# A change to a kernel

A Trainium2 kernel in Tile. Each change is traced through the code before it is run; then its result is given, and at the end why.

## The inputs

From the reference program:

~~~python
D_MODEL = 1024
BATCH = 1
SEQ = 256
DEPTH = 2
GRID_W = 64
CTX_LEN = 256
N_MIXERS = 2
N_ATTN_LAYERS = (DEPTH + N_MIXERS - 1) // N_MIXERS
N_RET_LAYERS = DEPTH // N_MIXERS
HEAD_DIM = 64
N_HEADS = D_MODEL // HEAD_DIM
N_KV_HEADS = N_HEADS // 4
GQA_GROUP = N_HEADS // N_KV_HEADS
WINDOW = 128
ATTN_BLOCK = 128
ATTN_PROJ = (N_HEADS + 2 * N_KV_HEADS) * HEAD_DIM
RET_HEADS = D_MODEL // 256
RET_QK_DIM = D_MODEL // RET_HEADS
RET_V_DIM = 2 * D_MODEL // RET_HEADS
RET_VWIDTH = 2 * D_MODEL
RET_CHUNK = 128
RET_PROJ = 2 * D_MODEL + 2 * RET_VWIDTH
D_FF = -(-8 * D_MODEL // (3 * 256)) * 256
ROPE_BASE = 10000.0
EPS = 1e-6
NEG_INF = -1e30
CHUNK = 64
WIN_CHUNKS = WINDOW // CHUNK
BAND = (WIN_CHUNKS + 1) * CHUNK
ATTN_WIDTH = D_MODEL // 2
N_Q_HEADS = ATTN_WIDTH // HEAD_DIM
N_KV_HEADS_2 = N_Q_HEADS // 4
KV_WIDTH = N_KV_HEADS_2 * HEAD_DIM
LRU_WIDTH = D_MODEL
LRU_BLOCKS = 16
LRU_BLOCK = LRU_WIDTH // LRU_BLOCKS
CONV_WIDTH = 4
LRU_C = 8.0
N_MEM = 256
def setup_inputs(seed=0):
    out = dict(first_inputs(seed))
    for name, value in second_inputs(seed + 1).items():
        if name != "x":
            out[name + "_2"] = value
    return out
def setup_inputs(seed=0):
    import zlib
    import numpy as np
    out = dict(_drawn_inputs(seed))
    spreads = {}
    factors = {'norm1_g': 6.348,
     'norm2_g': 5.336,
     'attn_q_norm': 8.0,
     'attn_k_norm': 8.0,
     'attn_sink': 8.0,
     'ret_gn_g': 8.0,
     'gate_bias_2': 3.754,
     'attn_sinks_2': 200.0,
     'lru_ba_2': 64.0,
     'lru_bx_2': 200.0,
     'mem_norm_2': 8.0,
     'ffn1_norm_2': 8.0,
     'w_attn_out_2': 12.498,
     'conv_w_2': 7.709,
     'conv_b_2': 64.0,
     'lru_wa_2': 8.0,
     'lru_wx_2': 24.435,
     'lru_lambda_2': 8.0,
     'ffn2_norm_2': 8.0,
     'w_lru_out_2': 2.852}
    for name, (base, spread) in spreads.items():
        noise = np.random.default_rng([zlib.crc32(name.encode()), seed]).standard_normal(out[name].shape)
        drawn = base * np.exp(spread * noise) if base else spread * noise
        out[name] = jnp.asarray(drawn.astype(out[name].dtype))
    for name, factor in factors.items():
        out[name] = (out[name] * factor).astype(out[name].dtype)
    return out
~~~

## The kernel

This version passes the check below. Parts that the changes do not touch are left out, as marked.

~~~python
from contextlib import ExitStack
import numpy as np
import concourse.bass as bass
import concourse.tile as tile
from concourse import mybir
F32 = mybir.dt.float32
F32R = mybir.dt.float32r
BF16 = mybir.dt.bfloat16
AF = mybir.ActivationFunctionType
ALU = mybir.AluOpType
AX = mybir.AxisListType
PSUM = bass.MemoryType.PSUM
D = 1024
KC = 8
# ... lines 15 to 25 left out
MIX_EARLY_G = 4
# ... lines 27 to 108 left out
    row = (np.arange(n) // 64).astype(np.float32)
    col = (np.arange(n) % 64).astype(np.float32)
    return row[:, None] * inv, col[:, None] * inv
def _const_tables():
    c = {}
    c["ident"] = np.eye(128, dtype=np.float32)
    ar, ac = _rope_ang(T, 64)
    d = np.arange(128) % 64
    ang = np.where((d < 32)[:, None], ar.T[d % 16], ac.T[d % 16])
    c["cos0"] = np.cos(ang).astype(np.float32)
    c["sin0"] = np.sin(ang).astype(np.float32)
    rot = np.zeros((128, 128), np.float32)
    for b in range(0, 128, 32):
        for j in range(16):
            rot[b + 16 + j, b + j] = -1.0
            rot[b + j, b + 16 + j] = 1.0
    c["rot"] = rot
    sel = np.zeros((128, 8, 32), np.float32)
    for ch in range(8):
        sel[:64, ch, 2 * ch] = 1.0
        sel[64:, ch, 2 * ch + 1] = 1.0
    c["sel"] = sel.reshape(128, 256)
    r = np.arange(128)
    m0 = np.where(r[None, :] <= r[:, None], 0.0, NEG)
    m1 = np.where(r[None, :] >= r[:, None], 0.0, NEG)
    c["wmask"] = np.concatenate([m0, m1], 1).astype(np.float32)
    ar, ac = _rope_ang(T, 256)
    ang = np.concatenate([ar.T, ac.T], 0)
    c["cos1"] = np.cos(ang).astype(np.float32)
    c["sin1"] = np.sin(ang).astype(np.float32)
    n = np.arange(T)
    c["rdist"] = np.concatenate([n[None, :] - r[:, None], n[None, :] - r[:, None] - 128], 1).astype(np.float32)
    w0 = np.where((r[None, :] // 64) <= (r[:, None] // 64), -np.abs(r[:, None] - r[None, :]).astype(np.float64), NEG)
    q1 = r + 128
    kc, qc = n[None, :] // 64, q1[:, None] // 64
    w1 = np.where((kc <= qc) & (kc >= qc - 2), -np.abs(q1[:, None] - n[None, :]).astype(np.float64), NEG)
    c["alibi"] = np.concatenate([w0, w1], 1).astype(np.float32)
    return c
CONST = _const_tables()
CONST_COMMON = ["ident"]
CONST_A = ["cos0", "sin0", "rot", "sel", "wmask"]
CONST_R = ["cos1", "sin1", "rdist"]
CONST_M = ["alibi"]
def _const_pack(names):
    return np.ascontiguousarray(np.concatenate([CONST[n] for n in names], 1))
def _const_at(names):
    at, o = {}, 0
    for n in names:
        at[n] = (o, CONST[n].shape[1])
        o += CONST[n].shape[1]
    return at, o
# ... lines 160 to 166 stand in the diff
    for m in range(8):
        if m >= MIX_EARLY_G:
            for b in range(3):
                o.append(("w_in", [(k, g0 + 8 * b + m) for k in range(KC)]))
        o.append(("w_attn_out", [(k, m) for k in range(4)]))
        o.append(("w_mem_out", [(k, m) for k in range(4)]))
        o.append(("w_lru_out", [(k, m) for k in range(8)]))
    o.append(("w_out", _order_proj(KC, G_OUT)))
    return o
def _prepare(inp):
    f = {k: np.asarray(v) for k, v in inp.items()}
    a = {}
    def fm(x):
        return np.ascontiguousarray(x.T.reshape(KC, 128, T).transpose(1, 0, 2)).reshape(128, KC * T)
    a["xT"] = fm(f["x"][0])
    a["cT"] = fm(f["ctx"][0])
    a["memT"] = fm(f["mem_2"][0])
    aw = f["ada_w"].reshape(2, 8, 128, 3, 16, 4, 32).transpose(0, 3, 1, 2, 5, 4, 6)
    a["ada"] = np.ascontiguousarray(aw).reshape(48, 128, 2048)
    qkv = f["attn_w_qkv"][0]
    wq = _cols_by_heads(qkv[:, :1024], HP, 64)
    wkv = qkv[:, 1024:]
    a["qkv"] = _tiles([
        (np.ascontiguousarray(wkv[:, :256]), _order_proj(KC, G_QKV_K)),
        (wq, _order_proj(KC, G_PAIR8)),
        (np.ascontiguousarray(wkv[:, 256:]), _order_proj(KC, G_QKV_K)),
    ])
    wo = f["attn_w_o"][0].reshape(16, 64, D)[HP].reshape(D, D)
    a["wo"] = _tiles([(wo, _order_proj(KC, G_WO))])
    w_in, w_out = f["ffn_w_in"], f["ffn_w_out"]
    a["ffn0"] = _tiles([
        (w_in[0], _order_ffn(G_FFN_H[0])), (w_out[0], [(k, m) for m in range(8) for k in range(11)]),
        (w_in[0], _order_ffn(G_FFN_H[1])), (w_out[0], [(k + 11, m) for k, m in _order_proj(11, G_DOWN_XC)]),
    ])
    down = [(k, m) for m in range(8) for k in range(NF)]
    a["ffn1"] = _tiles([(w_in[1], _order_ffn(G_FFN)), (w_out[1], down)])
    rw = f["ret_w_qkvg"][0]
    perm = np.concatenate([np.arange(0, 64), np.arange(128, 192), np.arange(64, 128), np.arange(192, 256)])
    rq = np.ascontiguousarray(rw[:, :1024].reshape(D, 4, 256)[:, :, perm].reshape(D, 1024))
    rk = np.ascontiguousarray(rw[:, 1024:2048].reshape(D, 4, 256)[:, :, perm].reshape(D, 1024))
    rv = np.ascontiguousarray(rw[:, 2048:4096])
    rg = np.ascontiguousarray(rw[:, 4096:])
    parts = []
    for h in range(4):
        parts.append((rq, _order_proj(KC, [[2 * h, 2 * h + 1]])))
        parts.append((rk, _order_proj(KC, [[2 * h, 2 * h + 1]])))
        parts.append((rv, _order_proj(KC, [[4 * h, 4 * h + 1], [4 * h + 2, 4 * h + 3]])))
        parts.append((rg, _order_proj(KC, [[4 * h, 4 * h + 1], [4 * h + 2, 4 * h + 3]])))
    a["ret"] = _tiles(parts)
    a["reto"] = _tiles([(f["ret_w_o"][0], _order_proj(16, G_RET_OUT))])
    for l in range(2):
# ... lines 218 to 266 left out
class _Kernel:
# ... lines 268 to 273 left out
    def split(self, hi, lo, src):
        self.nc.scalar.copy(hi, src)
        self.nc.vector.tensor_tensor(out=lo, in0=src, in1=hi.bitcast(F32), op=ALU.subtract)
    def mm3(self, ps, w, x, start, stop):
        nc = self.nc
        nc.tensor.matmul(ps, lhsT=w[0], rhs=x[0], start=start, stop=False)
        nc.tensor.matmul(ps, lhsT=w[0], rhs=x[1], start=False, stop=False)
        nc.tensor.matmul(ps, lhsT=w[1], rhs=x[0], start=False, stop=stop)
# ... lines 282 to 317 left out
    def rstd_steps(self, acc, inv_n, out):
        rs = self.rstd_rs(acc, inv_n)
        yield
        out.append(self.rstd_bc(rs))
        yield
# ... lines 323 to 327 left out
    def run(self):
        tc, nc, A = self.tc, self.nc, self.A
        with ExitStack() as es:
# ... lines 331 to 335 left out
            self.p_hl = P("hl", 4)
# ... lines 337 to 352 left out
            self.hh = base.tile([128, KC, 512], F32R, name="hh")
            self.hl = base.tile([128, KC, 512], F32R, name="hl_")
            self.kvd = [self.p_dram.tile([128, 2048], F32, name=f"kvd{l}") for l in range(2)]
            with ExitStack() as e1:
                self.p_b1 = e1.enter_context(tc.tile_pool(name="b1", bufs=1))
# ... lines 358 to 363 left out
    def ada_steps(self, l, groups, pool=None):
        nc = self.nc
        for g in groups:
            ps = self.pp()
            for k in range(KC):
# ... lines 369 to 374 left out
                if k < KC - 1:
                    yield
            self.ada_done(l, g, ps, 2)
            yield
    def ada_steps_v(self, l, pool):
        nc = self.nc
        for g in range(3):
            n = 2 if g == 0 else 1
            acc = [pool.tile([128, 2048], F32, name="ada_acc", tag=f"ada_acc{s}") for s in range(n)]
            for k in range(KC):
# ... lines 385 to 395 left out
                if k < KC - 1:
                    yield
# ... lines 398 to 403 left out
            yield
# ... lines 405 to 435 left out
    def norm_mod(self, l, which, s, acc):
        rs = self.rstd_rs(acc, 1.0 / D)
        yield
# ... lines 439 to 441 left out
        for k in range(KC):
            self.modulated(k, self.hh[:, k, o], self.hl[:, k, o], src[:, k], bc, G[:, k:k + 1], sh[:, k:k + 1])
        yield
    def hx(self, k):
        return self.hh[:, k, 0:256], self.hl[:, k, 0:256]
    def hxc(self, k):
        return self.hh[:, k], self.hl[:, k]
    def proj(self, ws, groups, nk, rhs, n, evac, each=None):
        per = 512 // n
        for gi, grp in enumerate(groups):
            nb = (len(grp) + per - 1) // per
            banks = [self.pp() for _ in range(nb)]
            ps = [banks[i // per][:, n * (i % per):n * (i % per) + n] for i in range(len(grp))]
            for k in range(nk):
                x = rhs(k)
                for i in range(len(grp)):
                    first = i % per == 0
                    last = i % per == per - 1 or i == len(grp) - 1
                    self.mm3(ps[i], ws.next(), x, k == 0 and first, k == nk - 1 and last)
                if each is not None:
                    each(gi, k)
            evac(grp, ps, banks)
    def proj_xc(self, ws, grp, nk, rhs, evac):
        tiles = [[ws.next() for _ in grp] for _ in range(nk)]
        for s in range(2):
            banks = [self.pp() for _ in range((len(grp) + 1) // 2)]
            ps = [banks[i // 2][:, 256 * (i % 2):256 * (i % 2) + 256] for i in range(len(grp))]
            for k in range(nk):
                x = tuple(v[:, 256 * s:256 * s + 256] for v in rhs(k))
                for i in range(len(grp)):
                    last = i % 2 == 1 or i == len(grp) - 1
                    self.mm3(ps[i], tiles[k][i], x, k == 0 and i % 2 == 0, k == nk - 1 and last)
            evac(s, grp, ps)
    def block1(self):
        nc, A = self.nc, self.A
        b1 = self.p_b1
# ... lines 478 to 480 left out
        cact = self.cact = b1.tile([128, KC, 32], F32, name="cact")
# ... lines 482 to 484 left out
        self.units = b1.tile([128, 2, 32], F32, name="units")
# ... lines 486 to 488 left out
        self.ada = [[b1.tile([128, 48], F32, name=f"ada{l}{s}") for s in range(2)] for l in range(2)]
# ... lines 490 to 513 left out
        ws = self.stream("ffn1")
# ... lines 515 to 518 left out
    def start(self, pool):
# ... lines 520 to 525 left out
        mhl = [pool.tile([128, KC, T], F32R, name=f"m{n}") for n in "hl"]
        kv = pool.tile([128, 2048], F32, name="kv")
        mk = [self.memkv(pool, M, *mhl, kv, l) for l in range(2)]
        for _ in range(2):
            next(mk[0])
# ... lines 531 to 533 left out
        for s, src in enumerate((self.X, self.C)):
# ... lines 535 to 537 left out
            for _ in range(2):
                next(ada0)
                if s == 0:
                    next(mk[0])
        for _ in range(3):
            next(ada0)
            next(mk[1])
# ... lines 545 to 549 left out
        for k in range(KC):
            for s in range(2):
                o = slice(256 * s, 256 * s + 256)
                hi, lo, x = self.hh[:, k, o], self.hl[:, k, o], xn[:, k, o]
# ... lines 554 to 558 left out
    def memkv(self, pool, M, mh, ml, kv, l):
# ... lines 560 to 564 left out
        ws = self.stream(f"memkv_{l}", 2 if l == 0 else 1)
# ... lines 566 to 575 left out
        for grp in ([0, 1], [2, 3]):
            self.proj(ws, [grp], KC, lambda k: (mh[:, k], ml[:, k]), 256, ev, norm if grp[0] == 0 else None)
            yield
        banks = [self.pp(), self.pp()]
        for k in range(KC):
            wh, wl = ws.next(4)
# ... lines 582 to 586 left out
            if k == 3:
                yield
# ... lines 589 to 591 left out
        yield
# ... lines 593 to 604 left out
    def attention0(self, pool):
# ... lines 606 to 614 left out
        ws = self.stream("qkv")
# ... lines 616 to 622 left out
        ada_each = lambda gi, k: next(ada, None) if k % 4 == 2 else None
# ... lines 624 to 677 left out
        self.proj(ws, G_QKV_K, KC, self.hxc, 512, ev_k, ada_each)
# ... lines 679 to 688 left out
        self.proj(ws, G_PAIR8, KC, self.hxc, 512, ev_q, ada_each)
# ... lines 690 to 759 left out
        def finish(c):
# ... lines 761 to 784 left out
            self.split(self.hh[:, c], self.hl[:, c], o)
        def values():
            banks = [self.pp(), self.pp()]
            for k in range(KC):
                wh, wl = ws.next(2)
                for t in range(4):
                    ps = banks[t // 2][:, 256 * (t % 2):256 * (t % 2) + 256]
                    s = slice(128 * t, 128 * t + 128)
                    nc.tensor.matmul(ps, lhsT=self.hh[:, k, s], rhs=wh, start=k == 0 and t % 2 == 0, stop=False)
                    nc.tensor.matmul(ps, lhsT=self.hh[:, k, s], rhs=wl, start=False, stop=False)
                    nc.tensor.matmul(ps, lhsT=self.hl[:, k, s], rhs=wh, start=False, stop=k == KC - 1 and t % 2 == 1)
# ... lines 796 to 809 left out
        self.out_xc(self.stream("wo"), G_WO, KC, self.hxc, g, lambda gi, k: next(ada, None) if k % 3 == 2 else None)
# ... lines 811 to 827 left out
    def out_xc(self, ws, groups, nk, rhs, g, each=None):
# ... lines 829 to 831 left out
        self.proj(ws, groups[:-1], nk, rhs, 512, ev, each)
        self.proj_xc(ws, groups[-1], nk, rhs, ev_xc)
    def ffn0(self, pool, ada1, norm_c):
        nc = self.nc
        ws = self.stream("ffn0")
        g = [self.ada_p(0, s, 5) for s in range(2)]
        for half in range(2):
            th = pool.tile([128, 11, 512], F32R, name="th", tag="th")
            tl = pool.tile([128, 11, 512], F32R, name="tl", tag="tl")
            for grp in G_FFN_H[half]:
                if len(grp) == 2:
                    tiles = [[ws.next() for _ in range(4)] for _ in range(KC)]
                    for s in range(2):
                        banks = [self.pp() for _ in grp]
                        for k in range(KC):
                            x = tuple(v[:, 256 * s:256 * s + 256] for v in self.hxc(k))
                            for i in range(4):
                                self.mm3(banks[i // 2][:, 256 * (i % 2):256 * (i % 2) + 256], tiles[k][i], x,
                                         k == 0 and i % 2 == 0, k == KC - 1 and i % 2 == 1)
                            if s == 0 and k in (2, 4):
                                next(norm_c)
                        for i, m in enumerate(grp):
# ... lines 854 to 859 left out
                            self.split(th[:, m, o], tl[:, m, o], h)
                    continue
                banks = [[self.pp(), self.pp()] for _ in grp]
                for k in range(KC):
                    x = self.hxc(k)
                    for i in range(len(grp)):
                        for u in range(2):
                            self.mm3(banks[i][u], ws.next(), x, k == 0, k == KC - 1)
                    if k == 2:
                        next(ada1, None)
                for i, m in enumerate(grp):
# ... lines 871 to 875 left out
                    self.split(th[:, m], tl[:, m], h)
            rhs = lambda k: (th[:, k], tl[:, k])
            if half == 0:
                self.proj(ws, G_DOWN, 11, rhs, 512, self.resid2(g, False)[0],
                          lambda gi, k: next(ada1, None) if k == 4 else None)
# ... lines 881 to 884 left out
    def ffn(self, pool, ws, acc, scal, next_g):
# ... lines 886 to 891 left out
        for grp in G_FFN:
            banks = [self.pp() for _ in grp]
            for k in range(KC):
                x = self.hx(k)
                for i in range(len(grp)):
                    for u in range(2):
                        self.mm3(banks[i][:, 256 * u:256 * u + 256], ws.next(), x, k == 0 and u == 0,
                                 k == KC - 1 and u == 1)
                if norm is not None and grp is G_FFN[0] and k in (2, 4):
                    next(norm)
            for i, m in enumerate(grp):
# ... lines 903 to 911 left out
                self.split(th[:, m], tl[:, m], h)
        self.acc_x = _Acc(self, self.p_sm, "accx")
        self.proj(ws, G_DOWN, NF, lambda k: (th[:, k], tl[:, k]), 256, self.resid1(scal, next_g))
    def resid1(self, scal, next_g):
        nc = self.nc
        def ev(grp, ps, banks):
            for i, m in enumerate(grp):
                x = self.X[:, m]
                nc.vector.scalar_tensor_tensor(out=x, in0=ps[i], scalar=scal(m), in1=x, op0=ALU.mult, op1=ALU.add)
                if next_g is not None:
                    self.gained(*self.hx(m), x, next_g[:, m:m + 1])
# ... lines 923 to 944 left out
    def retention(self, pool, norm_c, ec, ez):
# ... lines 946 to 960 left out
        ws = self.stream("ret")
# ... lines 962 to 977 left out
        def queries(h, each):
            qh, ql = hd[h]["q"] = [pool.tile([128, 512], F32R, name="q" + n, tag="q" + n) for n in "hl"]
            def ev(grp, ps, banks):
# ... lines 981 to 986 left out
                self.split(qh, ql, t1)
            self.proj(ws, [[0, 1]], KC, self.hx, 256, ev, each)
        def keys(h, each):
            kh, kl = hd[h]["k"] = [pool.tile([128, 2, 512], F32R, name="k" + n, tag="k" + n) for n in "hl"]
            def ev(grp, ps, banks):
                t1, t2 = tmp(512), tmp(512)
                for i in range(2):
# ... lines 994 to 996 left out
                    self.split(kh[:, i, 256:512], kl[:, i, 256:512], ps[i][:, 256:512])
                nc.vector.tensor_sub(t1[:, 0:256], t1[:, 0:256], t2[:, 256:512])
                nc.vector.tensor_add(t1[:, 256:512], t1[:, 256:512], t2[:, 0:256])
                for i in range(2):
                    s = slice(256 * i, 256 * i + 256)
                    self.split(kh[:, i, 0:256], kl[:, i, 0:256], t1[:, s])
            self.proj(ws, [[0, 1]], KC, self.hxc, 512, ev, each)
        def values(h):
            hd[h]["v"] = []
            for half in range(2):
                vh, vl = (pool.tile([128, 4, 256], F32R, name="v" + n, tag="v" + n, bufs=2) for n in "hl")
                hd[h]["v"].append((vh, vl))
                banks = [self.pp(), self.pp()]
                for k in range(KC):
                    wh, wl = ws.next(2)
                    for tt in range(4):
                        ps = banks[tt // 2][:, 256 * (tt % 2):256 * (tt % 2) + 256]
                        s = slice(128 * tt, 128 * tt + 128)
                        nc.tensor.matmul(ps, lhsT=self.hh[:, k, s], rhs=wh, start=k == 0 and tt % 2 == 0, stop=False)
                        nc.tensor.matmul(ps, lhsT=self.hh[:, k, s], rhs=wl, start=False, stop=False)
                        nc.tensor.matmul(ps, lhsT=self.hl[:, k, s], rhs=wh, start=False,
                                         stop=k == KC - 1 and tt % 2 == 1)
                for b in range(2):
                    f = lambda v: v[:, 2 * b:2 * b + 2].rearrange("p a d -> p (a d)")
                    self.split(f(vh), f(vl), banks[b])
        def scores(h):
            (qh, ql), (kh, kl) = hd[h]["q"], hd[h]["k"]
            Ph, Pl = hd[h]["P"] = [pool.tile([128, 4, 256], F32R, name="P" + n, tag="P" + n) for n in "hl"]
            Df = hd[h]["D"].rearrange("p a q -> p (a q)")
            for kp in range(2):
                ps = self.pa()
                for j in range(2):
                    kt = 2 * kp + j
                    for d in range(2):
                        ks = slice(128 * kt, 128 * kt + 128)
                        qs = slice(256 * d, 256 * d + 256)
                        self.mm3(ps[:, 256 * j:256 * j + 256], (kh[:, d, ks], kl[:, d, ks]), (qh[:, qs], ql[:, qs]),
# ... lines 1034 to 1038 left out
                self.split(f(Ph), f(Pl), p)
        def gates(h):
# ... lines 1041 to 1043 left out
            self.proj(ws, [[0, 1], [2, 3]], KC, self.hx, 256, ev)
        def outputs(h):
# ... lines 1046 to 1048 left out
            for mp in range(2):
                ps = self.pa()
                vh, vl = hd[h]["v"][mp]
                for j in range(2):
                    for kt in range(4):
                        ds = slice(128 * j, 128 * j + 128)
                        self.mm3(ps[:, 256 * j:256 * j + 256], (vh[:, kt, ds], vl[:, kt, ds]), (Ph[:, kt], Pl[:, kt]),
# ... lines 1056 to 1060 left out
            yield
# ... lines 1062 to 1068 left out
            yield
            rs = self.rstd_rs(ac2, 1.0 / 512)
            yield
            bc = self.rstd_bc(rs)
            for m in range(4):
                i = 4 * h + m
                o = O[:, m]
                nc.vector.scalar_tensor_tensor(out=o, in0=o, scalar=self.v("gn", i), in1=bc, op0=ALU.mult, op1=ALU.mult)
                nc.vector.tensor_mul(o, o, hd[h]["g"][:, m])
                self.split(zh[:, i], zl[:, i], o)
            yield
        for h in range(4):
            if h == 0:
                decay(0)
                queries(0, lambda gi, k: next(norm_c) if k in (1, 3) else None)
                ec.close()
                pz = ez.enter_context(self.pool("retz", side="right"))
                zh, zl = (pz.tile([128, 16, 256], F32R, name="z" + n) for n in "hl")
                keys(0, None)
            else:
                queries(h, None)
                o = outputs(h - 1)
                next(o)
                decay(h)
                keys(h, lambda gi, k: next(o) if k in (2, 5, 7) else None)
            values(h)
            scores(h)
            gates(h)
        o = outputs(3)
        next(o)
        g1 = self.ada_p(1, 0, 2)
        self.acc_x = _Acc(self, self.p_sm, "accx")
        self.proj(self.stream("reto"), G_RET_OUT, 16, lambda k: (zh[:, k], zl[:, k]), 256,
                  self.resid1(lambda m: g1[:, m:m + 1], None), lambda gi, k: next(o) if gi == 0 and k in (2, 5, 7) else None)
    def block2(self):
        nc = self.nc
        for l in range(2):
            with self.pool(f"b2f1{l}") as pool:
                self.ffn(pool, self.stream(f"b2ffn1_{l}"), self.acc_x, lambda m: 0.5, self.v(f"mix_norm{l}"))
            if self.stop == f"b2f1{l}":
                return self.dump([self.X])
            with self.pool(f"b2m{l}") as pool:
                self.mix(pool, l, self.acc_x)
            if self.stop == f"b2m{l}":
                return self.dump([self.X])
            nxt = self.v("ffn1_norm1") if l == 0 else self.v("final")
            with self.pool(f"b2f2{l}") as pool:
                self.ffn(pool, self.stream(f"b2ffn2_{l}"), self.acc_x, lambda m: 0.5, self.v("ffn1_norm1") if l == 0 else None)
            if self.stop == f"b2f2{l}":
                return self.dump([self.X])
        bc = self.rstd_bc(self.rstd_rs(self.acc_x, 1.0 / D))
        for k in range(KC):
            x = self.X[:, k]
            nc.vector.scalar_tensor_tensor(out=x, in0=x, scalar=self.v("final", k), in1=bc, op0=ALU.mult, op1=ALU.mult)
            nc.sync.dma_start(out=self.out[:, 256 * k:256 * k + 256], in_=x)
    def mix(self, pool, l, acc):
        nc, A = self.nc, self.A
# ... lines 1126 to 1132 stand in the diff
        slopes = pool.tile([128, 8, 128], BF16, name="slopes")
        for i in range(8):
            nc.vector.tensor_scalar_mul(slopes[:, i], self.identb, 8.0 * 2.0 ** -(HP2[i] + 1))
        nsink = tmp(8, "nsink")
        nc.vector.tensor_scalar_mul(nsink, self.v(f"sinks{l}"), -1.0)
        gbd = []
        for nm in ("lru_wa", "lru_wx"):
            w = pool.tile([128, 8, 128], F32, name=nm)
            nc.gpsimd.memset(w, 0.0)
            src = A[f"{nm}_{l}"].rearrange("p (b j) -> p b j", b=8)
            self.load2(w[0:64, :, 0:64], src[0:64])
            self.load2(w[64:128, :, 64:128], src[64:128])
            gbd.append(w)
        mk = pool.tile([128, 4, 256], F32, name="mk", tag="la")
        mv = pool.tile([128, 2, 512], F32, name="mv", tag="mul")
        self.load2(mk.rearrange("p h t -> p (h t)"), self.kvd[l][:, 0:1024])
        self.load2(mv.rearrange("p a d -> p (a d)"), self.kvd[l][:, 1024:2048])
        l1 = self.log1p(pool, self.exp_neg_abs(pool, self.v(f"lam{l}"), 8, "lea"), 8, "ll")
        sp4 = tmp(8, "sp4")
        nc.vector.scalar_tensor_tensor(out=sp4, in0=self.v(f"lam{l}"), scalar=0.0, in1=l1, op0=ALU.min,
                                       op1=ALU.subtract)
        nc.vector.tensor_scalar_mul(sp4, sp4, 4.0)
        half = {}
        for nm, n in (("gate_bias", 24), ("lru_ba", 8), ("lru_bx", 8)):
            half[nm] = com.tile([128, n], F32, name="h" + nm)
            nc.vector.tensor_scalar_mul(half[nm], self.v(f"{nm}{l}"), 0.5)
        ws = self.stream(f"mix_{l}")
        kf = tmp(256, "kf")
# ... lines 1161 to 1167 stand in the diff
        lru = (self.hh[:, :, 256:512], self.hl[:, :, 256:512])
        bcs = []
        norm = self.rstd_steps(acc, 1.0 / D, bcs)
        def scaled(dsts):
            def ev(grp, ps, banks):
                for i, m in enumerate(grp):
                    nc.vector.tensor_mul(dsts[m], ps[i], bcs[0])
            return ev
        d = {4: kf, 9: vT}
        for i in range(4):
            d[i] = cq[:, i]
            d[5 + i] = qf[:, i]
        def exps(p, banks, nb, sums, scale, nsink):
            mx = pool.tile([128, len(banks)], F32, name="mx", tag="mx", bufs=4)
            for i, b in enumerate(banks):
                nc.vector.reduce_max(out=mx[:, i:i + 1], in_=b, axis=AX.X)
            if nsink is None:
                nc.vector.tensor_scalar(out=nb, in0=mx, scalar1=-scale, scalar2=None, op0=ALU.mult)
            else:
                nc.vector.scalar_tensor_tensor(out=nb, in0=mx, scalar=-scale, in1=nsink, op0=ALU.mult, op1=ALU.min)
            for i, b in enumerate(banks):
                nc.scalar.activation(p[i], b, AF.Exp, scale=scale, bias=nb[:, i:i + 1], accum_out=sums[:, i:i + 1])
        def stats(n):
            return [pool.tile([128, n], F32, name=nm, tag=nm, bufs=4) for nm in ("nb", "sums")]
        def normal(dst, po, ri, w):
            bp = self.pa()
            for t in range(2):
                for j in range(128 // w):
                    i = t * (128 // w) + j
                    nc.tensor.matmul(bp[w * j:w * j + w, 128 * t:128 * t + 128],
                                     lhsT=ri[:, i:i + 1].to_broadcast([128, w]), rhs=self.ident,
                                     start=t == 0, stop=t == 1)
            o = pool.tile([128, 256], F32, name="of", tag="of", bufs=2)
            nc.scalar.copy(o, bp[:, 0:256])
            nc.vector.tensor_mul(o, po, o)
            self.split(*dst, o)
        def mem_job(h):
            bank = self.pa()
            for t in range(2):
                nc.tensor.matmul(bank[:, 256 * t:256 * t + 256], lhsT=cq[:, h, 128 * t:128 * t + 128], rhs=mk[:, h],
                                 start=t == 0, stop=t == 1)
            p = pool.tile([128, 2, 256], F32, name="p", tag="p", bufs=2)
            nb, sums = stats(2)
            exps([p[:, 0], p[:, 1]], [bank[:, 0:256], bank[:, 256:512]], nb, sums, 128 ** -0.5, None)
            yield
            pt = self.pa()
            for t in range(2):
                for kt in range(2):
                    o = 256 * kt + 128 * t
                    nc.tensor.transpose(pt[:, o:o + 128], p[:, t, 128 * kt:128 * kt + 128], self.ident)
            PM = pool.tile([128, 2, 256], F32, name="PM", tag="PT", bufs=3)
            nc.scalar.copy(PM.rearrange("p a q -> p (a q)"), pt)
            yield
            ri = self.softmax_den(pool, nb, sums, None, [1, 2])
            po = self.pa()
            for kt in range(2):
# ... lines 1224 to 1226 left out
        def win_job(c):
            cols = (slice(0, 128), slice(128, 384))
            nb, sums = stats(4)
            p = pool.tile([128, 2, 384], F32, name="p", tag="p", bufs=2)
            banks = [self.pa(), self.pa()]
            for t in range(2):
                n = 128 + 128 * t
                for j in range(2):
                    pr = slice(64 * j, 64 * j + 64)
                    nc.tensor.matmul(banks[j][:, cols[t]], lhsT=qf[pr, c, 128 * t:128 * t + 128], rhs=kf[pr, :n],
                                     start=t == 0, stop=False)
                for j in range(2):
                    nc.tensor.matmul(banks[j][:, cols[t]], lhsT=slopes[:, 2 * c + j], rhs=alb[:, 128 * t:128 * t + n],
                                     start=False, stop=t == 1)
            for t in range(2):
                i = slice(2 * t, 2 * t + 2)
                exps([p[:, j, cols[t]] for j in range(2)], [banks[j][:, cols[t]] for j in range(2)], nb[:, i],
                     sums[:, i], 0.125, nsink[:, 2 * c:2 * c + 2])
            yield
            PT = []
            for j in range(2):
                pt = self.pa()
                for kt in range(3):
                    o = slice(128 * kt, 128 * kt + 128)
                    nc.tensor.transpose(pt[:, o], p[:, j, o], self.ident)
                PT.append(pool.tile([128, 512], F32, name="PT", tag="PT", bufs=3))
                nc.scalar.copy(PT[j][:, 0:384], pt[:, 0:384])
            yield
            e = pool.tile([128, 4], F32, name="es", tag="es", bufs=2)
            for t in range(2):
                nc.vector.tensor_tensor(out=e[:, 2 * t:2 * t + 2], in0=nb[:, 2 * t:2 * t + 2],
                                        in1=self.v(f"sinks{l}", 2 * c, 2), op=ALU.add)
            nc.scalar.activation(e, e, AF.Exp)
            nc.vector.tensor_add(sums, sums, e)
            ri = pool.tile([128, 4], F32, name="ri", tag="ri", bufs=2)
            nc.vector.reciprocal(ri, sums)
            po = self.pa()
            for j in range(2):
                o = po[64 * j:64 * j + 64]
                nc.tensor.matmul(o[:, 0:256], lhsT=V[:, 0, 64 * j:64 * j + 64], rhs=PT[j][:, 0:256],
                                 start=True, stop=False)
            for j in range(2):
                o = po[64 * j:64 * j + 64]
                nc.tensor.matmul(o[:, 128:256], lhsT=V[:, 1, 64 * j:64 * j + 64], rhs=PT[j][:, 256:384],
                                 start=False, stop=True)
            normal((Oa[0][:, c], Oa[1][:, c]), po[:, 0:256], ri, 64)
        running = []
        def advance(*new):
            for g in new:
                next(g)
            running[:] = [g for g in running if next(g, self) is not self] + list(new)
        self.proj(ws, [[0, 1]], KC, self.hx, 256, scaled(d), lambda gi, k: next(norm) if k in (3, 6) else None)
        advance(mem_job(0))
        self.proj(ws, [[2, 3]], KC, self.hx, 256, scaled(d))
        advance(mem_job(1))
        self.proj(ws, [[4, 5]], KC, self.hx, 256, scaled(d))
        advance(mem_job(2))
        self.proj(ws, [[6, 7]], KC, self.hx, 256, scaled(d))
        advance(mem_job(3))
        self.proj(ws, [[8, 9]], KC, self.hx, 256, scaled(d))
        tp = self.pa()
        for t in range(2):
            nc.tensor.transpose(tp[:, 128 * t:128 * t + 128], vT[:, 128 * t:128 * t + 128], self.ident)
        nc.scalar.copy(V.rearrange("p a d -> p (a d)"), tp[:, 0:256])
        advance(win_job(0))
        def ev_yr(grp, ps, banks):
            for i, m in enumerate(grp):
                m -= 10
                y, u = (pool.tile([128, 256], F32, name=n, tag=n, bufs=2) for n in ("y", "yu"))
                nc.vector.tensor_mul(y, ps[i], bcs[0])
                nc.scalar.activation(u, y, AF.Square)
                nc.vector.tensor_scalar(out=u, in0=u, scalar1=0.044715, scalar2=1.0, op0=ALU.mult, op1=ALU.add)
# ... lines 1299 to 1307 stand in the diff
            for i, m in enumerate(grp):
                m -= 18
                xp = pool.tile([128, 259], F32, name="xp", tag="xp", bufs=2)
# ... lines 1311 to 1317 stand in the diff
                    nc.vector.scalar_tensor_tensor(out=xc, in0=xp[:, j:j + 256], scalar=cw(j, m), in1=xc,
                                                   op0=ALU.mult, op1=ALU.add)
        def lru_group(q):
            xc = xcs[q]
            a = pool.tile([128, 4, 256], F32, name="la", tag="la")
            ti = pool.tile([128, 4, 256], F32, name="ti", tag="ti")
            mu = pool.tile([128, 4, 256], F32, name="mul", tag="mul")
            for i in range(4):
                m = 4 * q + i
                ps = self.pa()
                nc.tensor.matmul(ps[:, 0:256], lhsT=gbd[0][:, m], rhs=xc[:, i], start=True, stop=True)
                nc.tensor.matmul(ps[:, 256:512], lhsT=gbd[1][:, m], rhs=xc[:, i], start=True, stop=True)
                nc.scalar.activation(a[:, i], ps[:, 0:256], AF.Tanh, scale=0.5, bias=half["lru_ba"][:, m:m + 1])
                nc.scalar.activation(ti[:, i], ps[:, 256:512], AF.Tanh, scale=0.5, bias=half["lru_bx"][:, m:m + 1])
                s = sp4[:, m:m + 1]
                nc.scalar.activation(a[:, i], a[:, i], AF.Exp, scale=s, bias=s)
                nc.scalar.activation(mu[:, i], a[:, i], AF.Square)
                nc.vector.tensor_scalar(out=mu[:, i], in0=mu[:, i], scalar1=1.0, scalar2=-1.0, op0=ALU.min,
                                        op1=ALU.mult)
                nc.vector.scalar_tensor_tensor(out=xc[:, i], in0=ti[:, i], scalar=1.0, in1=xc[:, i], op0=ALU.add,
                                               op1=ALU.mult)
            nc.scalar.activation(mu, mu, AF.Sqrt, bias=1.0)
            nc.vector.memset(mu[:, :, 0:1], 1.0)
            for i in range(4):
                m = 4 * q + i
                nc.vector.scalar_tensor_tensor(out=xc[:, i], in0=xc[:, i], scalar=0.5, in1=mu[:, i], op0=ALU.mult,
                                               op1=ALU.mult)
                hs = ti[:, i]
                nc.vector.tensor_tensor_scan(hs, a[:, i], xc[:, i], 0.0, op0=ALU.mult, op1=ALU.add)
                nc.vector.scalar_tensor_tensor(out=hs, in0=gy[:, m], scalar=0.5, in1=hs, op0=ALU.mult, op1=ALU.mult)
                self.split(lru[0][:, m], lru[1][:, m], hs)
        gt = {}
        def gates(m):
            for b in range(3):
                bank = self.pp()
                for k in range(KC):
                    self.mm3(bank[:, 0:256], ws.next(), self.hx(k), k == 0, k == KC - 1)
                g = com.tile([128, 256], F32, name="g", tag="g", bufs=3 * MIX_EARLY_G + 2)
# ... lines 1356 to 1369 stand in the diff
        mgl = pool.tile([128, 8, 256], F32R, name="mgl")
        for m in range(8):
            if m >= MIX_EARLY_G:
                gates(m)
            b0, b1 = self.pp(), self.pp()
            for k in range(4):
                self.mm3(b0[:, 0:256], ws.next(), (Oa[0][:, k], Oa[1][:, k]), k == 0, k == 3)
            for k in range(4):
                self.mm3(b0[:, 256:512], ws.next(), (Om[0][:, k], Om[1][:, k]), k == 0, k == 3)
            for k in range(8):
                self.mm3(b1[:, 0:256], ws.next(), (lru[0][:, k], lru[1][:, k]), k == 0, k == 7)
            t = [tmp(256, f"mg{i}", 2) for i in range(3)]
            for i, (b, ps) in enumerate(((0, b0[:, 0:256]), (2, b0[:, 256:512]), (1, b1[:, 0:256]))):
                nc.vector.scalar_tensor_tensor(out=t[i], in0=gt[b, m], scalar=1.0, in1=ps, op0=ALU.add, op1=ALU.mult)
            nc.vector.tensor_add(t[0], t[0], t[1])
            nc.vector.tensor_add(t[0], t[0], t[2])
            self.split(mgh[:, m], mgl[:, m], t[0])
        self.acc_x = _Acc(self, self.p_sm, "accx")
        self.proj(ws, G_OUT, KC, lambda k: (mgh[:, k], mgl[:, k]), 256,
                  self.resid1(lambda m: 0.5, self.v(f"ffn2_norm{l}")))
        es.close()
class _Acc:
    def __init__(self, kern, pool, name, n=KC):
        self.k, self.n, self.i = kern, n, 0
        self.parts = [pool.tile([128, 256], F32, name=name, tag=name, bufs=1)]
    def add(self, x):
        nc = self.k.nc
        if self.i == 0:
            nc.scalar.activation(self.parts[0], x, AF.Square)
        else:
            sq = self.k.p_sm.tile([128, 256], F32, name="sq", tag="t256", bufs=5)
            nc.scalar.activation(sq, x, AF.Square)
            nc.vector.tensor_add(self.parts[0], self.parts[0], sq)
        self.i += 1
class _Stream:
    def __init__(self, kern, ap, first):
        self.k, self.ap, self.i, self.first = kern, ap, 0, first
    def next(self, n=1):
        k = self.k
        b, j = divmod(self.i, 8)
        assert j + n <= 8
        if j == 0:
            if b % 2 == 0:
                self.raw = k.p_raw.tile([128, 2048], F32, name="raw", tag="raw")
                pieces = self.first if b == 0 else 1
                for i in range(pieces):
                    c = slice(2048 * i // pieces, 2048 * (i + 1) // pieces)
                    k.load(self.raw[:, c], self.ap[b // 2][:, c])
            self.hi = k.p_hl.tile([128, 1024], F32R, name="whi", tag="whi")
            self.lo = k.p_hl.tile([128, 1024], F32R, name="wlo", tag="wlo")
            o = 1024 * (b % 2)
            k.split(self.hi, self.lo, self.raw[:, o:o + 1024])
        self.i += n
        s = slice(128 * j, 128 * j + 128 * n)
        return self.hi[:, s], self.lo[:, s]
def build(tc, names, aps, out, stop=None):
    _Kernel(tc, dict(zip(names, aps)), out, stop).run()
def kernel(**inputs):
    import concourse.bacc as bacc
    from concourse.bass_utils import run_bass_kernel_spmd
    a = _prepare(inputs)
    nc = bacc.Bacc("TRN2", target_bir_lowering=False, num_devices=1)
    aps = [nc.dram_tensor(f"in_{n}", x.shape, mybir.dt.from_np(x.dtype), kind="ExternalInput").ap()
           for n, x in a.items()]
    out = nc.dram_tensor("out_0", (128, 2048), F32, kind="ExternalOutput").ap()
    with tile.TileContext(nc) as tc:
# ... lines 1436 to 1439 left out
~~~

## The check

Each version is built for the chip and then run in the instruction-level simulator with its race detector on. The run must end, and the outputs must be finite and agree with the reference within bounds. A version can fail by a data race, a semaphore race, a deadlock, NaN or inf, wrong values, a read of memory that it has not written, or a refusal by the build. The simulator fills memory that was never written with NaN and refuses most reads of bytes that still belong to an earlier tile. Tile gives a tile its slot at its first write; tiles of one tag take their slots in the order in which the code first writes them, while other ready work may be reordered; a deadlock over slots is found when the kernel is built.

## Change 1, to the kernel above

~~~diff
--- before.py
+++ after.py
@@ -160,7 +160,7 @@
 def _mix_orders():
     pairs = lambda a, b: ("w_in", _order_proj(KC, [[2 * i, 2 * i + 1] for i in range(a, b)]))
     g0 = 26
-    o = [pairs(0, 13)]
+    o = [pairs(0, 5), pairs(9, 11), pairs(5, 7), pairs(11, 13), pairs(7, 9)]
     for m in range(MIX_EARLY_G):
         for b in range(3):
             o.append(("w_in", [(k, g0 + 8 * b + m) for k in range(KC)]))
@@ -1126,7 +1126,7 @@
         tmp = lambda w, nm, bufs=1: pool.tile([128, w], F32, name=nm, tag=nm, bufs=bufs)
         com, es = pool, ExitStack()
         pool = es.enter_context(self.pool(f"mixe{l}"))
-        al = pool.tile([128, 384], F32, name="al", tag="xc")
+        al = pool.tile([128, 384], F32, name="al", tag="xc", bufs=2)
         self.load2(al, A["k_m"])
         alb = pool.tile([128, 384], BF16, name="alb")
         nc.vector.tensor_copy(alb, al)
@@ -1161,7 +1161,7 @@
         qf = pool.tile([128, 4, 256], F32, name="qf")
         vT = pool.tile([128, 256], F32, name="vT", tag="PT", bufs=3)
         V = pool.tile([128, 2, 128], F32, name="V")
-        cq = pool.tile([128, 4, 256], F32, name="cq")
+        cq = pool.tile([128, 4, 256], F32, name="cq", tag="xc", bufs=2)
         Oa = [com.tile([128, 4, 256], F32R, name=f"Oa{i}") for i in range(2)]
         Om = [com.tile([128, 4, 256], F32R, name=f"Om{i}") for i in range(2)]
         gy = pool.tile([128, 8, 256], F32, name="gy")
@@ -1299,9 +1299,6 @@
                 nc.vector.tensor_mul(u, u, y)
                 nc.scalar.activation(u, u, AF.Tanh, scale=float(np.sqrt(2.0 / np.pi)))
                 nc.vector.scalar_tensor_tensor(out=gy[:, m], in0=u, scalar=1.0, in1=y, op0=ALU.add, op1=ALU.mult)
-        for i in range(4):
-            self.proj(ws, [[10 + 2 * i, 11 + 2 * i]], KC, self.hx, 256, ev_yr)
-            advance(*[win_job(i + 1)] if i < 3 else [])
         cw = lambda j, m: self.v(f"conv_w{l}", 8 * j + m)
         xcs = {}
         def ev_xr(grp, ps, banks):
@@ -1311,7 +1308,7 @@
                 nc.vector.memset(xp[:, 0:3], 0.0)
                 nc.vector.tensor_mul(xp[:, 3:259], ps[i], bcs[0])
                 if m % 4 == 0:
-                    xcs[m // 4] = pool.tile([128, 4, 256], F32, name="xc", tag="xc")
+                    xcs[m // 4] = pool.tile([128, 4, 256], F32, name="xc", tag="xc", bufs=2)
                 xc = xcs[m // 4][:, m % 4]
                 nc.scalar.activation(xc, xp[:, 3:259], AF.Identity, scale=cw(3, m), bias=self.v(f"conv_b{l}", m))
                 for j in range(3):
@@ -1356,14 +1353,22 @@
                 nc.vector.tensor_mul(g, bank[:, 0:256], bcs[0])
                 nc.scalar.activation(g, g, AF.Tanh, scale=0.5, bias=half["gate_bias"][:, 8 * b + m:8 * b + m + 1])
                 gt[b, m] = g
+        self.proj(ws, [[18, 19]], KC, self.hx, 256, ev_xr)
+        advance(win_job(1))
+        self.proj(ws, [[20, 21]], KC, self.hx, 256, ev_xr)
+        advance(win_job(2))
+        self.proj(ws, [[10, 11]], KC, self.hx, 256, ev_yr)
+        advance(win_job(3))
+        lru_group(0)
+        self.proj(ws, [[12, 13]], KC, self.hx, 256, ev_yr)
         advance()
-        self.proj(ws, [[18, 19], [20, 21]], KC, self.hx, 256, ev_xr)
+        self.proj(ws, [[22, 23]], KC, self.hx, 256, ev_xr)
         advance()
-        lru_group(0)
-        self.proj(ws, [[22, 23], [24, 25]], KC, self.hx, 256, ev_xr)
+        self.proj(ws, [[24, 25], [14, 15]], KC, self.hx, 256, lambda *a: (ev_xr if a[0][0] >= 18 else ev_yr)(*a))
         lru_group(1)
+        self.proj(ws, [[16, 17]], KC, self.hx, 256, ev_yr)
         es.close()
-        for m in range(0, MIX_EARLY_G):
+        for m in range(MIX_EARLY_G):
             gates(m)
         pool = es.enter_context(self.pool(f"mixl{l}"))
         mgh = pool.tile([128, 8, 256], F32R, name="mgh")
~~~

### Trace

1. The hunks, in order.
- `_mix_orders`: the `w_in` order goes from `pairs(0, 13)` to pairs 0-4, 9-10, 5-6, 11-12, 7-8.
- `al`: tag "xc", now `bufs=2`.
- `cq`: moves into tag "xc" with `bufs=2`, shape [128, 4, 256].
- The loop of four `ev_yr` projections, with `advance(win_job(i + 1))` and one empty `advance()`, is removed.
- `xcs` tiles: tag "xc", `bufs=2`.
- The tail interleaves `ev_xr` and `ev_yr` projections with `win_job(1..3)`, `lru_group(0)` and `lru_group(1)`. `range(0, MIX_EARLY_G)` becomes `range(MIX_EARLY_G)`.

2. Does the packed weight order match the order in which `ws.next()` is consumed?
- `pairs(a, b)` gives groups `[2i, 2i+1]`. The packed column blocks are therefore 0-9, then 18,19,20,21, then 10,11,12,13, then 22,23,24,25, then 14,15,16,17.
- The code projects [0..9], [18,19], [20,21], [10,11], [12,13], [22,23], [24,25], [14,15], [16,17]. The two lists agree group by group.
- The count is 5+2+2+2+2 = 13 pairs of 16 tiles each, so the gate tiles still start after tile 208.
- The lambda receives `evac(grp, ps, banks)`, so `a[0][0]` is 24 (to `ev_xr`) and then 14 (to `ev_yr`). The stream is consistent.

3. Do all window jobs still run to their end? A job has two `yield`s. The first `next` does scores, the second does transposes, and the third finishes and drops it from `running`.
- `advance(win_job(0))`: mem2 ends, mem3 transposes.
- `advance(win_job(1))`: mem3 ends, win0 transposes.
- `advance(win_job(2))`: win0 ends, win1 transposes.
- `advance(win_job(3))`: win1 ends, win2 transposes.
- First `advance()`: win2 ends, win3 transposes.
- Second `advance()`: win3 ends.

The old code also made five calls plus one spare after win0. All four `Oa[:, c]` are written before `es.close()`.

4. Can the two slots of tag "xc" be handed round without a cycle? First writes come in the order `al`, `cq`, `xcs[0]`, `xcs[1]`.
- `al` takes slot 0 and is last read by `nc.vector.tensor_copy(alb, al)`.
- `cq` takes slot 1 at `scaled(d)` for blocks 0,1. Its last reader is the score matmul of `mem_job(3)`, `lhsT=cq[:, h, ...]`, traced before projection [8,9].
- `xcs[0]` is first written at [18,19] and finds `al`'s slot already released.
- `xcs[1]` is created at m = 22-18 = 4 and needs only `cq`'s slot, whose readers lie far earlier.

The slot size stays 4 KiB per partition. The tag grows by 4 KiB and the separate 4 KiB `cq` allocation goes, so the net growth is zero.

5. Tags "la" and "mul" hold one slot each: `mk` then `a`, and `mv` then `mu`.
- `mk` is last read in mem3's first stage. `mv` is read by lines left out at the end of `mem_job`, which complete for mem3 in `advance(win_job(1))`.
- `lru_group(0)` is traced two advances later, so these releases depend on nothing after it.
- `lru_group(1)` waits for group 0's `a`, `ti` and `mu`. The last reader of `ti` is `self.split(lru[0][:, m], ...)`, after the read of `gy`. That read is taken up next.

6. Who writes `gy[:, m]` before `lru_group(0)` reads it?
- The only writer is `scalar_tensor_tensor(out=gy[:, m], in0=u, scalar=1.0, in1=y, ...)` in `ev_yr`, with `m -= 10`.
- Projection [10,11] writes `gy[:, 0]` and `gy[:, 1]`. Projection [12,13] writes `gy[:, 2]` and `gy[:, 3]`.
- The new order is `proj [[10, 11]]`, `advance(win_job(3))`, `lru_group(0)`, then `proj [[12, 13]]`.
- `lru_group` is a plain function without `yield`, so its whole body is traced at the call. Its second loop runs `m = 4 * q + i` and reads `in0=gy[:, m]`.
- i=0 reads `gy[:, 0]` and i=1 reads `gy[:, 1]`, both written.
- i=2 reads `gy[:, 2]`, bytes 2048-3071 of each partition's row, and i=3 reads `gy[:, 3]`, bytes 3072-4095. No earlier traced instruction writes them.

Tile records dependencies in trace order. The later writes by [12,13] are therefore ordered after these reads, and nothing makes the reads wait for them. The removed loop wrote all eight blocks before any `lru_group` call, and that ordering went with it.

7. The same question for `lru_group(1)`, m = 4..7.
- [14,15] writes `gy[:, 4]` and `gy[:, 5]` in the mixed call just before it.
- [16,17] writes `gy[:, 6]` and `gy[:, 7]`, and it is traced after `lru_group(1)`. The reads at i=2 and i=3 again come before their writers.
- The `xc` inputs are complete in both calls: [18..21] fill `xcs[0]` blocks 0-3, and [22..25] fill `xcs[1]` blocks 0-3.

8. What do the unwritten bytes of `gy` hold at that read?
- `gy` lives in pool `mixe{l}` and gets its address at the write of `gy[:, 0]`. Blocks 2 and 3 of that address hold whatever lay there before.
- `mix` runs after `start`, `attention0`, `ffn0`, `retention` and the pool `b2f1{l}`. All of these pools have closed and held large tiles, for example `th`/`tl` at 22 KiB each in `ffn0`. The bytes most likely still belong to an earlier tile, and the simulator refuses such a read.
- The pool addresses are decided in lines left out. If these bytes were never touched they would be NaN.
- Either way it is a read of memory this tile has not written.

9. Remaining places, briefly.
- PSUM: each `proj` takes one `self.pp()` bank per pair (`per = 2`), with `start` only at `k == 0 and first`. `lru_group(0)` now draws `self.pa()` tiles while win3's two score banks are traced. Those banks are read by `exps` within win3's first stage and released there, so no later stage holds them.
- `lru` is `self.hh[:, :, 256:512]`, while the later projections read `self.hx`, columns 0:256. The ranges are disjoint.
- Tags "p" (2 slots) and "PT" (3 slots) see the same job sequence as before. `y`, `yu` and `xp` are written and consumed inside one evacuation.
- No new operand type or engine appears. The `range` edit changes nothing.

10. Weighing the findings. The weight order, job counts, slot handover and space all close, so the build should succeed. The fault of step 6 holds on every schedule: in layer 0, `lru_group(0)` reads `gy[:, 2]` before any write. The read of `gy[:, 6]` in `lru_group(1)` follows later. The likeliest first report is a refused read of bytes still owned by an earlier tile. That those bytes are untouched and hold NaN is the second possibility.

Verdict before the run: it reads memory that it has not written, or goes out of bounds (chance of passing: 2 in 100).

### Result

The version read memory that it had not written, or went out of bounds.

~~~text
RuntimeError: Attempt to read data for sbuf tensor gy_13279 (id: 1540) accessed memory that's potentially conflicting with
  - zh_5822 (line 1086, 
~~~

## Trying a fix

Step 6 found this fault, and step 8 its form: gy_13279 (id 1540) is the tile read, while zh_5822 and line 1086 belong to the retention tile whose bytes may conflict; the list is cut there. Step 7's twin in `lru_group(1)` is mended too.

~~~diff
--- before.py
+++ after.py
@@ -1360,12 +1360,12 @@
         self.proj(ws, [[10, 11]], KC, self.hx, 256, ev_yr)
         advance(win_job(3))
+        self.proj(ws, [[12, 13]], KC, self.hx, 256, ev_yr)
         lru_group(0)
-        self.proj(ws, [[12, 13]], KC, self.hx, 256, ev_yr)
         advance()
         self.proj(ws, [[22, 23]], KC, self.hx, 256, ev_xr)
         advance()
         self.proj(ws, [[24, 25], [14, 15]], KC, self.hx, 256, lambda *a: (ev_xr if a[0][0] >= 18 else ev_yr)(*a))
+        self.proj(ws, [[16, 17]], KC, self.hx, 256, ev_yr)
         lru_group(1)
-        self.proj(ws, [[16, 17]], KC, self.hx, 256, ev_yr)
         es.close()
         for m in range(MIX_EARLY_G):
~~~

Projections 10-13 now fill `gy` blocks 0-3 before `lru_group(0)`, and 14-17 fill blocks 4-7 before `lru_group(1)`. The stream is still consumed in packed order, because neither group call takes weights, and no tile or slot is added. Both groups stay before `es.close()`, and `xcs[1]` can still take the slot of `cq`. The left-out lines of `mem_job` and the pool sizes leave a small risk of a second fault. Chance of passing: 93 in 100.

The patched version passed the check.

The run confirms steps 6 and 7 together: with each block of `gy` written first, the check passes. The version was not run on a chip. The patch cures the fault, and no run tested either move alone. It moves the whole of each group behind one more projection, although only the multiply by `gy[:, m]` and the `split` after it depend on that projection. `lru_group(0)` still stands ahead of projections 14-17, while `lru_group(1)` stands behind all of projections 0-25, as it did before the change. No other printed place needs mending.

## Why change 1 failed

Tile derives dependencies from trace order, so a read waits only for writes traced before it. The check supplies the deciding rule: most reads of bytes that still belong to an earlier tile are refused, this one among them. The printed part of the message names no block; `gy[:, 2]` in layer 0 is the likely one. Before the change the removed loop wrote all eight blocks ahead of both group calls. The code settles the harm on a chip (not run): stale bytes would multiply `hs` and reach the output through the `b1` matmuls.

The trace in hindsight. Step 6 decided it, and step 7 found the same fault in the second group. The result settles the doubt of steps 8 and 10: the refusal over an earlier tile's bytes came before any NaN was reported. Step 8 rested on a guess about pool addresses, step 5 on the left-out end of `mem_job`, and step 9 on the unprinted `pp` and `pa`. The patched version moves both groups behind their last writer, and its pass bears out the weight order, slots and space that steps 2, 4 and 5 accepted.

To carry over. When calls that fill a multi-block tile such as `gy` are interleaved with the function that consumes it, list for each block index read which call writes it, and check that this call is traced earlier.
